# Transformer layer with convolution and attention branches, squared-ReLU MLP and embedding gate

A Trainium2 kernel in Tile, and a series of changes to it. Each change is traced through the code, then its result is given.

The kernel runs one transformer layer over 1056 columns. Its largest products use a seven-product Strassen-Winograd scheme in which helpers such as `half_w`, `load_w` and `part_t` split each operand into a float32r high part and a low part, and `products` issues three matmuls per term and `k`. `run` advances a body generator and, after each of its steps, every generator in `side`, so weight fetches, `prepare` and `mean_squares` are interleaved with the matmuls. In the up projection, `up_early` makes the first two products of sets 0 to 3 and `up_set` then makes the remaining products of every set. Tracked dependencies and slot releases order the work, while `tc.manual_schedule(engines=MM)` keeps ACT, PE, DVE and Pool in the order in which the code is written.

## The inputs

The reference program's inputs, by name, type and shape:

~~~text
x_prompt: float32 [1, 1024, 1024]
x_sample: float32 [1, 32, 1024]
p_prompt: float32 [1, 1, 1024, 256]
p_sample: float32 [1, 1, 32, 256]
cache_k: float32 [1, 1, 256, 8, 64]
cache_v: float32 [1, 1, 256, 8, 64]
cache_conv: float32 [1, 1, 2, 512]
g_mix: float32 [1, 1024]
w_in: float32 [1, 1024, 5120]
conv_w: float32 [1, 3, 512]
w_attn_out: float32 [1, 512, 1024]
w_conv_out: float32 [1, 512, 1024]
w_o: float32 [1, 1024, 1024]
g_ffn: float32 [1, 1024]
w_up: float32 [1, 1024, 4096]
w_down: float32 [1, 4096, 1024]
g_ple: float32 [1, 1024]
w_ple_gate: float32 [1, 1024, 1024]
w_ple: float32 [1, 256, 1024]
g_final: float32 [1024]
~~~

## The kernel

This version passes the check below. Parts that the changes do not touch are left out, as marked.

~~~python
from contextlib import ExitStack
from functools import partial
import concourse.bass as bass
import concourse.tile as tile
from concourse import mybir
from concourse.masks import make_identity
from concourse._compat import with_exitstack
F32 = mybir.dt.float32
F32R = mybir.dt.float32r
AF = mybir.ActivationFunctionType
ALU = mybir.AluOpType
PSUM = bass.MemoryType.PSUM
P = 128
D = 1024
KD = D // P
SEQ = 1024
DEC = 32
T = SEQ + DEC
TT = T // 3
NTT = 3
PAST = 256
NH = 8
HD = 64
SB = 512
CW = 512
PLE = 256
DFF = 4096
NSET_ = DFF // (2 * P)
EPS = 1e-6
HALVES = ("B11", "B21", "B22", "T1", "T2", "T3", "T4")
NBUF = 34
RB = 4
EB = 4
POOL_Y = (4, 5)
SHB = 4
AT1 = (10, 4, 6, 8, 12, 18)
AT2 = (0, 4, 6, 8, 10, 13)
NEARLY = 4
AT_IN = (4, 8, 10, 12, 14, 18)
READY = (8, 9, 10, 11, 12, 13)
CFILL = 4
ORDER = "LSAFBFG"
START = 2.5
MM = {mybir.EngineType.Activation, mybir.EngineType.PE, mybir.EngineType.DVE, mybir.EngineType.Pool}
@with_exitstack
# ... lines 46 to 51 left out
):
    nc = tc.nc
    cpool = ctx.enter_context(tc.tile_pool(name="cpool", bufs=1))
    bpool = ctx.enter_context(tc.tile_pool(name="bpool", bufs=NBUF))
    wraw = ctx.enter_context(tc.tile_pool(name="wraw", bufs=RB))
    wsp = ctx.enter_context(tc.tile_pool(name="wsp", bufs=2))
    dpool = ctx.enter_context(tc.tile_pool(name="dpool", bufs=1, space=bass.MemoryType.DRAM))
    def blk(name, dt=F32, shape=None):
        return bpool.tile(shape or [P, T], dt, tag="B", name=name)
    ts = [slice(t * TT, (t + 1) * TT) for t in range(NTT)]
    ident = cpool.tile([P, P], F32, name="ident")
    make_identity(nc, ident)
    ones = cpool.tile([P, P], F32, name="ones")
    nc.vector.memset(ones, 1.0)
    eps_t = cpool.tile([P, 1], F32, name="eps_t")
    nc.vector.memset(eps_t, EPS)
    keep = cpool.tile([P, DEC], F32, name="keep")
    drop = cpool.tile([P, DEC], F32, name="drop")
# ... lines 70 to 76 left out
    vecT = cpool.tile([P, 52], F32, name="vecT")
# ... lines 78 to 81 left out
    def raw_w(w, n, kb, name):
        raw = wraw.tile([P, kb, P], F32, tag="raw", name=f"raw_{name}")
        nc.sync.dma_start(raw, w[n])
        return raw
    def load_w(w, n, kb, name, raw=None):
        if raw is None:
            raw = raw_w(w, n, kb, name)
        hi = wsp.tile([P, kb, P], F32R, tag="whi", name=f"whi_{name}")
        lo = wsp.tile([P, kb, P], F32R, tag="wlo", name=f"wlo_{name}")
# ... lines 91 to 107 left out
    TH = T // 2
    TQ = TH // 2
    halves = [slice(0, TH), slice(TH, T)]
    quarters = [slice(t * TQ, (t + 1) * TQ) for t in range(4)]
    oper = {k: [None] * 4 for k in ("B11", "B12", "B21", "B22", "T1", "T2", "T3", "T4")}
    add, sub = ALU.add, ALU.subtract
    dve, pool = nc.vector.tensor_tensor, nc.gpsimd.tensor_tensor
    raws, ws, side = {}, {}, []
    wpool, pools, turn = [None], [], [0]
    spare_ps = []
    def group(name, n=TT):
# ... lines 119 to 122 left out
        return p_.tile([P, 384], F32, tag="g", name=name)[:, :n]
    def operand(k, j):
        oper[k][j] = d = blk(f"{k}_{j}", F32R, [P, 2, TH])
        return d
    def mix(out, a, g, b, op):
        nc.vector.scalar_tensor_tensor(out, a, g, b, op0=ALU.mult, op1=op)
    def part_t(k, j, src):
        d = operand(k, j)
        nc.scalar.copy(d[:, 0, :], src)
        dve(d[:, 1, :], src, d[:, 0, :].bitcast(F32), op=sub)
    def half_w(src, name):
        h = wpool[0].tile([P, 4, P], F32R, tag="sh", name=f"sh{name}", bufs=SHB)
        nc.scalar.copy(h, src)
        l = wpool[0].tile([P, 4, P], F32R, tag="sl", name=f"sl{name}", bufs=SHB)
        dve(l, src, h.bitcast(F32), op=sub)
        return h, l
    def even_odd(w):
        return [tuple(x[:, i::2, :] for x in w) for i in range(2)]
    def fetch_pair(s_, w, n):
        raws[s_] = [raw_w(w, i, KD, f"{s_}_{i - n}") for i in (n, n + 1)]
    def prepare_plain(s_, i):
        w = load_w(None, 0, KD, f"{s_}_{i}", raw=raws[s_][i])
        ws.setdefault(s_, {}).update(zip(("A21", "A22") if i else ("A11", "A12"), even_odd(w)))
    def prepare(s_, at=(6, 8, 10, 12, 14, 18), by=None):
        r1, r2 = raws.pop(s_)
        a11, a12, a21, a22 = r1[:, 0::2, :], r1[:, 1::2, :], r2[:, 0::2, :], r2[:, 1::2, :]
        by = by or pool
        s2, s3, s4 = (wpool[0].tile([P, 4, P], F32, tag="s", name=f"s{i}_{s_}", bufs=3) for i in (2, 3, 4))
        w = ws[s_] = {}
        def first():
            w.update(zip(("A11", "A12"), even_odd(load_w(None, 0, KD, f"{s_}", raw=r1))))
        def part(k, src):
            w[k] = half_w(src, f"{k}_{s_}")
        steps = {
            0: [partial(by, s3, a11, a21, op=sub)],
            1: [partial(by, a21, a21, a22, op=add)],
            2: [partial(by, s2, a21, a11, op=sub)],
            3: [partial(by, s4, s2, a12, op=sub)],
        }
        parts = [partial(part, k, x) for k, x in (("S1", a21), ("S2", s2), ("S3", s3), ("S4", s4), ("A22", a22))]
        for n, g in zip(at, [first] + parts):
            if g is not first or s_ not in held_p:
                steps.setdefault(n, []).append(g)
        for n in range(max(at) + 1):
            for f in steps.get(n, ()):
                f()
            yield
    held_p, c11 = {}, {}
    early_raw, early_w = {}, {}
    def early_fetch(s_, w, n):
        early_raw[s_] = raw_w(w, n, KD, f"e{s_}")
    def early_split(s_):
        early_w[s_] = even_odd(load_w(None, 0, KD, f"e{s_}", raw=early_raw.pop(s_)))
    def early_first(s_, t):
        p_ = early_ps[s_, t] = products(f"e{s_}_{t}", ((early_w[s_][0], "B11"),), quarters[t])
        nc.scalar.copy(held_p[s_][:, quarters[t]], p_)
    def early_second(s_, t):
        p_ = early_ps.pop((s_, t))
        products("", ((early_w[s_][1], "B21"),), quarters[t], p_)
        return p_
    early_ps = {}
    def products(name, terms, c, p_=None, ks=range(4), first=None, last=True):
        new = p_ is None if first is None else first
        if p_ is None:
            p_ = group(f"ps_{name}", TQ)
        n = 0
        for (wh, wl), b in terms:
            for k in ks:
                o, z = oper[b][k], last and n == len(ks) * len(terms) - 1
                on = dict(skip_group_check=not (new and last))
                nc.tensor.matmul(p_, wh[:, k, :], o[:, 0, c], start=new and n == 0, stop=False, **on)
                nc.tensor.matmul(p_, wh[:, k, :], o[:, 1, c], start=False, stop=False, **on)
                nc.tensor.matmul(p_, wl[:, k, :], o[:, 0, c], start=False, stop=z, **on)
                n += 1
        return p_
    def seven(s_, m1, m2, last, after=None):
        after = after or {}
        w = ws.pop(s_)
        u2, s5 = ([wpool[0].tile([P, TQ], F32, tag=k, name=f"{k}_{s_}{t}") for t in range(2)] for k in ("u2", "s5"))
        q = [(t, quarters[t], quarters[2 + t]) for t in range(2)]
        x, z = [None] * 2, [None] * 2
        def product(a, b, t, on=None):
            return products(f"{a}{s_}_{t}", ((w[a], b),), quarters[t], on)
        def done(k):
            after.get(k, int)()
        if s_ in held_p:
            p1 = [held_p[s_][:, quarters[t]] for t in range(2)]
# ... lines 210 to 218 left out
        else:
            p1 = [wpool[0].tile([P, TQ], F32, tag="p1", name=f"p1_{s_}{t}") for t in range(2)]
# ... lines 221 to 232 left out
            for t, a, b in q:
                dve(m1[:, a], product("A12", "B21", t), p1[t], op=add)
                yield
            done("11")
        for t, a, b in q:
            product("S3", "T3", t, x[t])
            if s_ in held_p:
                dve(u2[t], u2[t], p1[t], op=add)
            dve(m2[:, b], x[t], s5[t], op=sub)
            yield
        done("22")
        for t, a, b in q:
            product("S4", "B22", t, z[t])
            dve(m1[:, b], u2[t], z[t], op=sub)
            yield
        done("12")
        for t, a, b in q:
            product("A22", "T4", t, x[t])
            if s_ in held_p:
                dve(m2[:, a], x[t], p1[t], op=add)
                last(m2, a)
            else:
                last(m2, a, x[t])
            yield
            if t == 0:
                done("near")
        held_p.pop(s_, None)
        done("21")
    def after(n, *gens):
        for _ in range(n):
            yield
        for g in gens:
            yield from g
    def call(f, *a):
        f(*a)
        yield
    def run(body):
        for _ in body:
            for g in list(side):
                if next(g, g) is g:
                    side.remove(g)
    goff = (3 * SB + 3 * CW) // P
    coff = 3 * SB // P
    SETS = [("g", 0), ("g", 2)] + [(nm, 0) for nm in ("cc", "cx", "cb", "q", "k", "v")] + [("g", 8)]
# ... lines 277 to 279 left out
    def load_x(h, c):
        for j in range(4):
            nc.sync.dma_start(
                xw[h][j][:, :, c], xf[2 * j : 2 * j + 2, :, h * TH + c.start : h * TH + c.stop].rearrange("e p t -> p e t")
            )
# ... lines 285 to 291 left out
    def fetch_in(s_):
        nm, n = SETS[s_]
        fetch_pair(f"i{s_}", w_in, base[nm] + n)
    fetch_in(1)
    rows = []
    def load_rows(i):
        n = P if i < 8 else DEC
        if i < 3:
            rows.append(blk(f"xr{i}", shape=[P, D]))
        nc.sync.dma_start(rows[i % 3][:n, :], xr_[i * P : i * P + n, :])
    gps = ctx.enter_context(tc.tile_pool(name="gps", bufs=2, space=PSUM))
    tps = ctx.enter_context(tc.tile_pool(name="tps1", bufs=2, space=PSUM))
    c_in = ExitStack()
    wpool[0] = c_in.enter_context(tc.tile_pool(name="ipool", bufs=2))
    ips = c_in.enter_context(tc.tile_pool(name="ips", bufs=4, space=PSUM))
    pools[:] = [ips, gps, ips]
    rs = blk("rs")
    ssq = cpool.tile([P, 9], F32, name="ssq")
    rst = cpool.tile([P, 9], F32, name="rst")
# ... lines 311 to 318 left out
    def sums_x():
        x = [dict(x11=xw[0][j][:, 0, :], x21=xw[0][j][:, 1, :], x12=xw[1][j][:, 0, :], x22=xw[1][j][:, 1, :]) for j in range(4)]
        g = [(gmix[:, 2 * j : 2 * j + 1], gmix[:, 2 * j + 1 : 2 * j + 2]) for j in range(4)]
        def scaled_t3(j):
            nc.scalar.activation(x[j]["x12"], x[j]["x12"], AF.Copy, scale=g[j][0])
            mix(x[j]["x22"], x[j]["x22"], g[j][1], x[j]["x12"], sub)
        def t1(j):
            mix(x[j]["x12"], x[j]["x11"], g[j][0], x[j]["x12"], sub)
        def t2(j):
            mix(x[j]["x11"], x[j]["x11"], g[j][0], x[j]["x22"], add)
        def t4(j):
            mix(x[j]["x21"], x[j]["x21"], g[j][1], x[j]["x11"], sub)
        def parts(k, js):
            for j in js:
                part_t(k, j, x[j][{"T1": "x12", "T2": "x11", "T3": "x22", "T4": "x21"}[k]])
        def each(f, js=range(4)):
            for j in js:
                f(j)
        near, far = (0, 1), (2, 3)
        each(scaled_t3, near)
        yield
        each(scaled_t3, far)
        each(t1)
        yield
        for k in ("T1", "T3"):
            parts(k, near)
            yield
            parts(k, far)
# ... lines 347 to 349 left out
        yield
        parts("T2", near)
        each(t4, near)
        yield
        parts("T2", far)
# ... lines 355 to 357 left out
        yield
        parts("T4", near)
        yield
        parts("T4", far)
    def spread(r9, dst, q0):
        w = min(3 * P, T - q0 * P)
        pr = tps.tile([P, 512], F32, tag="tp", name="pr")
        for i in range(q0, q0 + 3):
            n = P if i < 8 else DEC
            dg = cpool.tile([P, P], F32, tag="dg", name="dg", bufs=3)
            nc.vector.tensor_scalar(dg, ident, r9[:, i : i + 1], None, op0=ALU.mult)
            nc.tensor.matmul(pr[:, (i - q0) * P : (i - q0) * P + n], ones, dg[:, :n], start=True, stop=True)
        if dst is not None:
            nc.scalar.copy(dst[:, q0 * P : q0 * P + w], pr[:, :w])
# ... lines 372 to 388 left out
    gd = dpool.tile([16, P, T], F32, name="gd")
    NSET = DFF // (2 * P)
    NCH = 2
    NP_ = NSET // NCH
    md_ = {(k, c): dpool.tile([NP_, P, T // 2], F32, name=f"md{k}{c}") for k in HALVES for c in range(NCH)}
    def md(k, s_):
        return md_[k, s_ // NP_][s_ % NP_]
    sqd = dpool.tile([P, T], F32, name="sqd")
    xd = dpool.tile([KD, P, T], F32, name="xd")
    xe = dpool.tile([KD, P, T], F32, name="xe")
    td = [dpool.tile([KD // 2, P, T // 2], F32, name=f"td{k}") for k in range(4)]
    qd = dpool.tile([4, P, 2, SEQ], F32, name="qd")
    kd = dpool.tile([4, 2, P, SEQ], F32, name="kd")
    vd = dpool.tile([4, 2, P, 8 * P], F32, name="vd")
    cvd = dpool.tile([4, 2, P, T], F32, name="cvd")
    ed = dpool.tile([KD, P, T], F32, name="ed")
# ... lines 405 to 407 left out
    qsT, ksT, vsT = ([cpool.tile(sh, F32, name=f"{nm}s{p}") for p in range(4)] for nm, sh in (("q", [P, DEC]), ("k", [P, DEC]), ("v", [P, P])))
    for p_ in range(4):
        nc.gpsimd.memset(vsT[p_], 0.0)
    vlast = cpool.tile([64, 4, 2, 4], F32, name="vlast")
    def feed(units):
        got = {}
        def fetch(upto):
            for i in range(len(units)):
                if i <= upto and i not in got:
                    got[i] = units[i][0]()
        fetch(1)
        w = units[0][1](got[0])
        yield
        for i, (_, _, body, (at, ahead), then) in enumerate(units):
            it, n, last = body(w), 0, i + 1 == len(units)
            while True:
                if n == at:
                    fetch(i + ahead)
                if n == then and not last:
                    w = units[i + 1][1](got[i + 1])
                size = next(it, it)
                if size is it:
                    break
                n += 1
                yield size
    def scaled(m, by=None):
        if by is None:
            dve(m, m, rs, op=ALU.mult)
        else:
            nc.vector.scalar_tensor_tensor(m, m, by, rs, op0=ALU.mult, op1=ALU.mult)
    def keys_or_queries(nm, p, m):
        scaled(m, HD**-0.5 if nm == "q" else None)
# ... lines 440 to 455 left out
    def values(p, m):
# ... lines 457 to 466 left out
        pt = tps.tile([P, 4, P], F32, tag="tp", name=f"pts_v{p}")
# ... lines 468 to 472 left out
        for q0 in (0, 4):
            pt = tps.tile([P, 4, P], F32, tag="tp", name=f"pt_v{p}_{q0}")
# ... lines 475 to 483 left out
    def conv_in(nb, m):
# ... lines 485 to 492 left out
        e = cpool.tile([P, 4], F32, tag="ce", name=f"ce{nb}", bufs=2)
        s = cpool.tile([P, 2], F32, tag="cs", name=f"cs{nb}", bufs=2)
# ... lines 495 to 499 left out
        yield
        mix(y[:, 1:], u[:, : T - 1], w1, y[:, 1:], add)
        nc.vector.tensor_scalar(s, e[:, 0:2], w0, None, op0=ALU.mult)
        mix(s, e[:, 1:3], w1, s, add)
        yield
        mix(y[:, 2:], u[:, : T - 2], w0, y[:, 2:], add)
        mix(y[:, SEQ : SEQ + 2], e[:, 2:4], w2, s, add)
        yield
    def conv_gate(nb, m):
# ... lines 509 to 527 left out
    def follow(nm, n, ms, wait=0):
        gens = []
        for p, m in zip((n, n + 1), ms):
# ... lines 531 to 537 left out
            else:
                gens.append({"cx": conv_in, "cb": conv_gate, "g": gate_done}[nm](p, m))
        side.extend([after(wait, gens[0]), after(wait + {"v": 6, "cx": 8, "cb": 7, "g": 3}.get(nm, 1), gens[1])])
    def first_gates():
        m, late = [blk(f"sg{n}") for n in range(2)], []
# ... lines 543 to 588 left out
    def copy_of(m, c, src):
        nc.scalar.copy(m[:, c], src)
# ... lines 591 to 602 left out
    def gate_fetch_(n):
        return raw_w(w_in, goff + n, KD, f"g{n}")
    def gate_parts(n, raw):
        return even_odd(load_w(None, 0, KD, f"g{n}", raw=raw))
    plan, hooks = [], {}
    graw, gw, gsg = {}, {}, {}
    def hook(i, *fs):
        hooks.setdefault(i, []).extend(fs)
    def put(gen, size, count):
        plan.extend([(size, partial(next, gen, None))] * count)
    def gate_fetch(n):
        graw[n] = gate_fetch_(n)
    def gate_split(n):
        gw[n] = gate_parts(n, graw.pop(n))
    def gate_pieces(n, t):
        if n not in gsg:
            gsg[n] = blk(f"sg{n}")
        yield from gate_group(n, gw[n], gsg[n], t)
    def gate_store(n):
        nc.sync.dma_start(gd[n], gsg.pop(n))
# ... lines 623 to 646 left out
    def p_fetch():
        for f in range(2):
            praw.append(blk(f"pr{f}"))
            nc.sync.dma_start(praw[f], pT[f])
# ... lines 651 to 658 left out
    def embed_fetch(g):
        raw = ew[g] = wraw.tile([P, 8, P], F32, tag="raw", name=f"raw_pw{g}")
        nc.sync.dma_start(raw.rearrange("p (n k) c -> p n k c", k=2), w_ple[4 * g : 4 * g + 4].rearrange("n p k c -> p n k c"))
    def embed_split(g):
        ew[g] = load_w(None, 0, 8, f"pw{g}", raw=ew[g])
# ... lines 664 to 685 left out
    def queries(p, j, c):
        q = live["q", p, j, c] = apool.tile([P, 2, 256], F32R, tag="Q", name=f"q{p}{j}{c}", bufs=3)
# ... lines 688 to 691 left out
    def scores(p, j, i):
        q, kk = live["q", p, j, i // 2], st["k", p, j]
        L = P * (i + 1)
        nh = 1 if L <= 512 else 2
        W = L // nh
        z = zps.tile([P, 2, 512], F32, tag="z", name=f"z{p}{j}{i}")
# ... lines 698 to 704 left out
        r = apool.tile([P, SEQ], F32, tag="R", name=f"r{p}{j}{i}", bufs=4)
# ... lines 706 to 708 left out
    def earlier(a, fill):
        n = a.shape[-1]
        nc.gpsimd.affine_select(
            a, a, pattern=[[-1, n]], compare_op=ALU.is_gt, fill=fill, base=0, channel_multiplier=1
        )
    def remains(r, L):
        rev = r[:, L - 1 :: -1] if L == r.shape[-1] else r[:, :L][:, ::-1]
        nc.vector.tensor_tensor_scan(rev, rev, rev, 1.0, ALU.mult, ALU.bypass)
    def sticks(s, r, L):
        remains(r, L)
        nc.vector.tensor_tensor(s[:, : L - 1], s[:, : L - 1], r[:, 1:L], op=ALU.mult)
    def weigh(p, j, i):
        remains(*live[p, j, i])
    def turned(shape, name):
        late_ps.append(late_ps.pop(0))
        return late_ps[-1].tile(shape, F32, tag="tp", name=name)
    def flip(p, j, i):
# ... lines 726 to 728 left out
        if u == 0:
            live["A"] = [[None, None], [None, None]]
            for s_ in range(2):
# ... lines 732 to 734 left out
                for hl in range(2):
                    if nblk == 4:
                        a = blk(f"at{nm}{hl}{s_}", F32R, [P, 4, 256])
                    else:
                        a = apool.tile([P, 2, 256], F32R, tag="A2", name=f"at{nm}{hl}{s_}", bufs=2)
                    live["A"][hl][s_] = a
        A = live["A"]
# ... lines 742 to 758 left out
    def gather(p, j, c):
        A = live.pop(("A", p, j, c))
# ... lines 761 to 773 left out
        lo = tpool.tile([64, 256], F32, tag="avl", name=f"avl{p}{j}{c}", bufs=2)
# ... lines 775 to 778 left out
    def split_into(h, l, src, parts):
        for c in parts:
            nc.scalar.copy(h[:, c], src[:, c])
            nc.vector.tensor_tensor(l[:, c], src[:, c], h[:, c].bitcast(F32), op=ALU.subtract)
    def conv_part(i):
        for j, to in enumerate((ch, cl)):
            r = blk(f"cv{i}{j}", F32R)
            nc.sync.dma_start(r.bitcast(F32), cvd[i, j])
            to.append(r)
# ... lines 788 to 796 left out
    def branch_high(b):
        nm, n = b
        hi = wsp.tile([P, 4, P], F32R, tag="whi", name=f"whi_o{nm}{n}")
        nc.scalar.copy(hi, fetched[b][0])
        made[b] = hi
    def branch_low(b):
        nm, n = b
        lo = wsp.tile([P, 4, P], F32R, tag="wlo", name=f"wlo_o{nm}{n}")
        dve(lo, fetched[b][0], made[b].bitcast(F32), op=sub)
        made[b] = made[b], lo
    def gate_ready(b):
        return b[1] + (8 if b[0] == "c" else 0) in READY
    def branch_scale(b):
        if gate_ready(b):
            return
        sg = fetched[b][1]
        dve(sg, sg, rs, op=ALU.mult)
    def branch_sigmoid(b):
        if gate_ready(b):
            return
        nc.scalar.activation(fetched[b][1], fetched[b][1], AF.Sigmoid)
# ... lines 818 to 823 left out
    def branch_post(b, t):
        sg = fetched[b][1][:, ts[t]]
        dve(mg[b[1]][:, ts[t]] if b[0] == "c" else sg, made.pop((b, t)), sg, op=ALU.mult)
    def merge_add(n, c):
        dve(mg[n][:, c], mg[n][:, c], fetched["a", n][1][:, c], op=add)
    def merge_high(n, c):
        if len(mh) == n:
            mh.append(blk(f"mh{n}", F32R))
            ml.append(blk(f"ml{n}", F32R))
        nc.scalar.copy(mh[n][:, c], mg[n][:, c])
    def merge_low(n, c):
        dve(ml[n][:, c], mg[n][:, c], mh[n][:, c].bitcast(F32), op=sub)
    cw = {}
    def conv_high(n):
        w = cw[n] = blk(f"cw{n}", F32R, [P, 2, 4, P])
        nc.scalar.copy(w[:, 0], fetched["c", n][0])
        if not gate_ready(("c", n)):
            dve(fetched["c", n][1], fetched["c", n][1], rs, op=ALU.mult)
    def conv_low(n):
        w = cw[n]
        dve(w[:, 1], fetched["c", n][0], w[:, 0].bitcast(F32), op=sub)
    def conv_gates(n):
        branch_sigmoid(("c", n))
        mg.append(fetched["c", n][1])
# ... lines 848 to 880 left out
    SEQ_B = [("c", CFILL)]
# ... lines 882 to 931 left out
    LK = PAST + DEC
# ... lines 933 to 940 left out
    def sample_keys():
        for p in range(4):
            nc.scalar.copy(sampled[1][p // 2][:, p % 2, PAST:], ksT[p])
# ... lines 944 to 962 left out
    def ahead(n):
        while n > 0:
            fill(done + min(n, 1))
            n -= 1
            yield
# ... lines 968 to 995 left out
    tpool = c_att.enter_context(tc.tile_pool(name="tpool", bufs=2))
    zps = c_att.enter_context(tc.tile_pool(name="zps", bufs=1, space=PSUM))
    aps = c_att.enter_context(tc.tile_pool(name="aps", bufs=2, space=PSUM))
    late_ps = [tps, aps]
    apool = c_att.enter_context(tc.tile_pool(name="apool", bufs=2))
    pools[:] = [gps]
    osT = tpool.tile([P, 4, DEC], F32, tag="os", name="osT", bufs=1)
# ... lines 1003 to 1042 left out
    SAMPLE_AT = {4: 1, 8: 1, 9: 1, 10: 1, 11: 1, 12: 1, 14: 1}
    nf = ORDER.count("F")
    LAST = len(steps)
    def blocks_at(n):
        return steps[n][2] + 1 if 0 <= n < LAST else 0
# ... lines 1048 to 1080 left out
    with tc.manual_schedule(engines=MM):
# ... lines 1082 to 1085 left out
        for n in range(LAST + 3):
# ... lines 1087 to 1098 left out
            for op in ORDER:
                if op == "S" and n < LAST:
                    scores(*steps[n])
                    if n == LAST - 1:
                        zf = zps.tile([P, 2, 512], F32, tag="z", name="zf")
# ... lines 1104 to 1135 left out
    gps2 = ctx.enter_context(tc.tile_pool(name="gps2", bufs=4, space=PSUM))
    c_mlp = ExitStack()
    fpool = wpool[0] = c_mlp.enter_context(tc.tile_pool(name="fpool", bufs=2))
    pools[:] = [gps, gps2, gps2]
    turn[0] = 0
    def row_rms(src, r9, blocks, name, square=False):
        ps = tps.tile([P, 512], F32, tag="tp", name=f"ps_{name}")
        for i in blocks:
            m = P if i < 8 else DEC
            nc.tensor.matmul(ps[:m, i : i + 1], src[:, i * P : i * P + m], ones[:, 0:1], start=True, stop=True)
        b0, b1 = blocks[0], min(8, blocks[-1] + 1)
        for m, a, b in ((P, b0, b1), (DEC, 8, blocks[-1] + 1)):
            if a >= b:
                continue
            if square:
                nc.vector.tensor_scalar(r9[:m, a:b], ps[:m, a:b], 1.0 / D, EPS, op0=ALU.mult, op1=ALU.add)
            else:
                nc.scalar.activation(r9[:m, a:b], ps[:m, a:b], AF.Sqrt, bias=eps_t[:m], scale=1.0 / D)
        nc.vector.reciprocal(r9[:, b0 : blocks[-1] + 1], r9[:, b0 : blocks[-1] + 1])
    def inv_rms(src, r, name, square=False):
        r9 = cpool.tile([P, 9], F32, name=f"r9{name}")
# ... lines 1157 to 1160 left out
    x1 = []
    ssq1 = blk("ssq1")
    rs2 = None
    def operands(n):
# ... lines 1165 to 1171 left out
    def sums(j, e, o):
# ... lines 1173 to 1177 left out
        mix(t1, x11, ge, x12, ALU.subtract)
        mix(t2, x22, go, t1, ALU.add)
        mix(x22, x22, go, x12, ALU.subtract)
        mix(x21, x21, go, t2, ALU.subtract)
        return {"T1": t1, "T2": t2, "T3": x22, "T4": x21}
    raw_t = [None] * (KD // 2)
    def fetch_t(j, pair):
        t_ = blk(f"rt{j}{pair}", F32, [P, 2, TH])
        for i in range(2):
            nc.sync.dma_start(t_[:, i, :], td[2 * pair + i][j])
        raw_t[j] = raw_t[j] or {}
        raw_t[j].update({f"T{2 * pair + i + 1}": t_[:, i, :] for i in range(2)})
    def part_raw(k, j):
        part_t(k, j, raw_t[j][k])
    def fetch_up(s_):
        fetch_pair(f"u{s_}", w_up, 2 * s_)
    def early_up(s_):
        early_fetch(f"u{s_}", w_up, 2 * s_)
    wo, xs = {}, {}
    def wo_fetch(n):
        xs[n] = blk(f"xr{n}")
        wo[n] = raw_w(w_o, n, KD, f"wo{n}")
        nc.sync.dma_start(xs[n], xf[n])
    def wo_high(n):
        hi = wsp.tile([P, KD, P], F32R, tag="whi", name=f"whi_wo{n}")
        nc.scalar.copy(hi, wo[n])
        wo[n] = wo[n], hi
    def wo_low(n):
        raw, hi = wo[n]
        lo = wsp.tile([P, KD, P], F32R, tag="wlo", name=f"wlo_wo{n}")
        dve(lo, raw, hi.bitcast(F32), op=sub)
        wo[n] = hi, lo
    def wo_group(n, t, ks, ps=None):
        if ps is None:
            ps = wo[n, t] = group(f"ps_wo{n}_{t}")
        (hi, lo), c = wo[n], ts[t]
        for k in ks:
            nc.tensor.matmul(ps, hi[:, k, :], mh[k][:, c], start=k == 0, stop=False, skip_group_check=True)
            nc.tensor.matmul(ps, hi[:, k, :], ml[k][:, c], start=False, stop=False, skip_group_check=True)
            nc.tensor.matmul(ps, lo[:, k, :], mh[k][:, c], start=False, stop=k == KD - 1, skip_group_check=True)
    def wo_post(n, t):
        dve(xs[n][:, ts[t]], wo.pop((n, t)), xs[n][:, ts[t]], op=add)
    def wo_after(n):
        x1.append(xs[n])
        nc.sync.dma_start(xd[n], xs[n])
        operands(n)
        q = ssq1 if n == 0 else blk(f"sq{n}")
        nc.scalar.square(q, xs[n])
        if n:
            (dve if n == KD - 1 else pool)(ssq1, ssq1, q, op=add)
    def wo_sums(n):
        if n % 2 and n < KD - 1:
            for k, src in sums(n // 2, x1[n - 1], x1[n]).items():
                nc.sync.dma_start(td["T1 T2 T3 T4".split().index(k)][n // 2], src)
    def output_projection():
        for n in range(KD):
# ... lines 1234 to 1239 left out
            else:
                early_split("u0")
            if n == 0:
                branch_post(("a", KD - 1), 2)
# ... lines 1244 to 1259 left out
            wo_group(n, 1, range(KD))
            wo_post(n, 0)
            wo_sums(n - 1)
            wo_group(n, 2, range(KD))
            wo_post(n, 1)
        wo_post(KD - 1, 2)
        early_split("u1")
        wo_after(KD - 1)
    def mean_squares():
        nonlocal rs2
        ss = blk("ssb")
        nc.sync.dma_start(ss, sqd)
        for _ in range(8):
            yield
        rs2 = blk("rs2")
        for c in ts:
            ps = tps.tile([P, 512], F32, tag="tp", name=f"ps_ms{c.start}")[:, :TT]
            nc.tensor.matmul(ps, ones, ss[:, c], start=True, stop=True)
            nc.vector.tensor_scalar(rs2[:, c], ps, 1.0 / D, EPS, op0=ALU.mult, op1=ALU.add)
            yield
            yield
        for i in range(0, T, 132):
            nc.vector.reciprocal(rs2[:, i : i + 132], rs2[:, i : i + 132])
            yield
    bh, bl = [None] * KD, [None] * KD
    def relu2(m, c, src=None):
        nc.scalar.activation(m[:, c], m[:, c] if src is None else src, AF.Relu)
    def square(m, c):
        nc.scalar.square(m[:, c], m[:, c])
    def mid_sums(s_, m1, m2):
        a, b = halves
        ta, tb = blk(f"ta{s_}", F32, [P, 2, TH]), blk(f"tb{s_}", F32, [P, 2, TH])
        dve(ta[:, 0, :], m1[:, a], m1[:, b], op=sub)
        nc.sync.dma_start(md("T1", s_), ta[:, 0, :])
        dve(m1[:, b], m2[:, b], m1[:, b], op=sub)
        nc.sync.dma_start(md("T3", s_), m1[:, b])
        dve(ta[:, 1, :], m1[:, b], m1[:, a], op=add)
        nc.sync.dma_start(md("T2", s_), ta[:, 1, :])
        yield
        dve(tb[:, 0, :], m2[:, a], ta[:, 1, :], op=sub)
        nc.sync.dma_start(md("T4", s_), tb[:, 0, :])
    def up_early():
        order = [("P", 0), ("P", 1), ("C", 0), ("C", 1), ("P", 2), ("C", 2), ("P", 3), ("C", 3)]
        splits = {("C", 0): 2, ("C", 1): 3}
        for k, i in order:
            s_ = f"u{i}"
            if k == "P":
                if i % 2 == 0:
                    pair, out = (blk(f"{c}{i}", F32, [P, 2, TH]) for c in ("pe", "ce"))
                held_p[s_], c11[i] = pair[:, i % 2, :], out[:, i % 2, :]
            for t in range(2):
                if k == "P":
                    early_first(s_, t)
                else:
                    p_ = early_second(s_, t)
                    relu2(c11[i], quarters[t], p_)
                if t == 1 and (k, i) in splits:
                    early_split(f"u{splits[k, i]}")
                yield
            if k == "C":
                nc.scalar.square(c11[i], c11[i])
                nc.sync.dma_start(md("B11", i), c11.pop(i))
    def up_set(s_):
        m1, m2 = blk(f"m1_{s_}"), blk(f"m2_{s_}")
        if s_ < NEARLY:
            nc.sync.dma_start(m1[:, halves[0]], md("B11", s_))
        sums_ = mid_sums(s_, m1, m2)
        def done(m, i, c, key):
            square(m, halves[c])
            nc.sync.dma_start(md(key, s_), m[:, halves[c]])
        def c11():
            relu2(m1, halves[0])
            done(m1, 0, 0, "B11")
        def c22():
            relu2(m2, halves[1])
            done(m2, 1, 1, "B22")
        def c12():
            relu2(m1, halves[1])
            square(m1, halves[1])
        def c21():
            done(m2, 1, 0, "B21")
            if s_ < NEARLY:
                next(sums_)
                side.append(after(1, sums_))
            else:
                next(sums_, None)
        ends = {"11": c11, "22": c22, "12": c12, "21": c21}
        if s_ >= NEARLY:
            ends["near"] = partial(next, sums_)
        return seven(f"u{s_}", m1, m2, relu2, ends)
    SEVEN = (
        ("P1", "A11", "B11"), ("P2", "A12", "B21"), ("P5", "S1", "T1"), ("P6", "S2", "T2"),
        ("P7", "S3", "T3"), ("P4", "A22", "T4"), ("P3", "S4", "B22"),
    )
    ND = NCH * 7 * 4
    dws, opd, mraw, sw, dt_ = {}, {}, {}, {}, {}
    def unit(u):
        c, r = divmod(u, 28)
        i, n2 = divmod(r, 4)
        return c, i, n2
    def quarter_w(to, a, b, c, n2):
        n = 2 * n2 + a
        nc.sync.dma_start(to, w_down[n, b][:, c * NP_ : (c + 1) * NP_, :])
    def fetch_w(u):
        c, i, n2 = unit(u)
        k = SEVEN[i][0]
        raw = dws[u] = wraw.tile([P, NP_, P], F32, tag="raw", name=f"raw_dn{u}")
        a, b = {"P2": (0, 1), "P5": (1, 1), "P4": (1, 1), "P3": (0, 1)}.get(k, (0, 0))
        quarter_w(raw, a, b, c, n2)
        if k == "P5":
            sw[n2] = swp.tile([P, T], F32, tag="sw", name=f"sw{u}")
            quarter_w(sw[n2][:, : NP_ * P].rearrange("p (k n) -> p k n", n=P), 1, 0, c, n2)
        elif k == "P7":
            dws[u] = raw, wraw.tile([P, NP_, P], F32, tag="raw", name=f"raw_dn{u}b")
            quarter_w(dws[u][1], 1, 0, c, n2)
    def sum_w(u):
# ... lines 1376 to 1385 left out
        else:
            dve(s, s, raw, op=add if k == "P5" else sub)
            dws[u] = s
    def high_w(u):
        hi = wsp.tile([P, NP_, P], F32R, tag="whi", name=f"whi_dn{u}")
        nc.scalar.copy(hi, dws[u])
        dws[u] = dws[u], hi
    def low_w(u):
        raw, hi = dws[u]
        lo = wsp.tile([P, NP_, P], F32R, tag="wlo", name=f"wlo_dn{u}")
        dve(lo, raw, hi.bitcast(F32), op=sub)
        dws[u] = hi, lo
    def fetch_mid(v):
        c, i, j = unit(v)
        mraw[v] = blk(f"mr{v}", F32, [P, 2, TH])
        nc.sync.dma_start(mraw[v], md_[SEVEN[i][2], c][2 * j : 2 * j + 2].rearrange("s p t -> p s t"))
    def fetch_mids(a, b):
        for v in range(a, b):
            fetch_mid(v)
    def high_mid(v):
        h = blk(f"fh{v}", F32R, [P, 2, TH])
        nc.scalar.copy(h, mraw[v])
        opd[v] = h
    def low_mid(v):
        l = blk(f"fl{v}", F32R, [P, 2, TH])
        dve(l, mraw.pop(v), opd[v].bitcast(F32), op=sub)
        opd[v] = opd[v], l
# ... lines 1413 to 1417 left out
    def held(k, n2):
        return dt_[k][n2 // 2][:, n2 % 2, :]
    later = []
    def settle(n=1):
        for _ in range(min(n, len(later))):
            later.pop(0)()
    def fetch_x(c, n, h):
        if c < NCH - 1:
            e = dp.tile([P, TH], F32, tag="e", name=f"e{c}{n}{h}", bufs=EB)
# ... lines 1427 to 1432 left out
    def into_x(c, n, h, src, e):
        (dve if c == NCH - 1 else pool)(src, src, rs2[:, halves[h]], op=ALU.mult)
        def whole():
            dve(e, e, src, op=add)
            if c < NCH - 1:
                nc.sync.dma_start(xe[n][:, halves[h]], e)
            else:
                q = dp.tile([P, TH], F32, tag="q", name=f"q{n}{h}", bufs=2)
# ... lines 1441 to 1444 left out
    def squares(n, h, q):
        if not seen:
            seen["ssq2"] = blk("ssq2")
        s2 = seen["ssq2"][:, halves[h]]
        if h in seen:
            dve(s2, s2, q, op=add)
        else:
            nc.vector.tensor_copy(s2, q)
        seen[h] = True
    def norm_late(n, c):
        g = gple[:, n : n + 1]
# ... lines 1456 to 1460 left out
    def down_unit(u):
# ... lines 1462 to 1465 left out
        e = None
        ends = {"P2": (0, 0), "P7": (1, 1), "P4": (1, 0), "P3": (0, 1)}.get(k)
        if ends:
            n, h = 2 * n2 + ends[0], ends[1]
            e = fetch_x(c, n, h)
        if k in ("P1", "P5", "P6"):
            d = state({"P1": "b1", "P5": "b5", "P6": "b6"}[k], n2)
        elif k in ("P2", "P7"):
            d = dp.tile([P, TH], F32, tag="e", name=f"c{u}", bufs=EB)
# ... lines 1475 to 1503 left out
    PASSES = ((0, 1, 2, 3, 4, 5, 6, 7), (6, 7, 0, 1, 2, 3, 4, 5), (4, 5, 1, 2, 3, 0, 6, 7))
    todo = [(t, n) for t, ns in enumerate(PASSES) for n in ns]
    KEPT = {(1, 1), (1, 2), (1, 3), (2, 7)}
    SPLITS = [(0, n) for n in range(KD)] + [(1, n) for n in range(6)] + [(2, 0), (2, 6), (2, 7)]
    rf = cpool.tile([P, 9], F32, name="rf")
    nc.vector.memset(rf, 1.0)
    r9 = cpool.tile([P, 9], F32, name="r9n2")
    nc.vector.memset(r9, 1.0)
    praws, pws, ems, pgs = {}, {}, {}, {}
    LW = T - 2 * 3 * P
    lr = tt[2]
    LB = LW // 3
    def ple_fetch(i):
        if i < len(SPLITS):
            praws[i] = raw_w(w_ple_gate, SPLITS[i][1], KD, f"pg{i}")
    def ple_high(i):
# ... lines 1520 to 1523 left out
        else:
            hi = wsp.tile([P, KD, P], F32R, tag="whi", name=f"whi_pg{i}")
            lo = wsp.tile([P, KD, P], F32R, tag="wlo", name=f"wlo_pg{i}")
        nc.scalar.copy(hi, praws[i])
        pws[n] = hi, lo
    def ple_low(i):
        hi, lo = pws[SPLITS[i][1]]
        dve(lo, praws.pop(i), hi.bitcast(F32), op=sub)
    def embedding(u):
        if u < len(todo):
            t, n = todo[u]
            e = ems[u] = swp.tile([P, T], F32, tag="sw", name=f"em{u}")
            nc.sync.dma_start(e[:, tt[t]], ed[n][:, tt[t]])
    def gate_of(u):
        t, n = todo[u]
        pgs[u] = group(f"ps_pg{u}", 384)[:, : tt[t].stop - tt[t].start]
        gemm(pgs[u], pws[n], 0, bh, bl, tt[t], (1, 3, 5, 7, 0, 2, 4, 6))
    def tile_g(name, t):
        return lpool.tile([P, 384], F32, tag="g", bufs=5, name=name)[:, : tt[t].stop - tt[t].start]
# ... lines 1543 to 1548 left out
    def post_b(u):
        t, n = todo[u]
        g, xx = gs.pop(u), x1[n][:, tt[t]]
        dve(g, ems.pop(u)[:, tt[t]], g, op=ALU.mult)
        pool(xx, xx, g, op=add)
    def post_c(u, by=pool):
        t, n = todo[u]
        xx, ssq = x1[n][:, tt[t]], seen["ssq3"][:, tt[t]]
        if n == PASSES[t][0]:
            nc.scalar.square(ssq, xx)
        else:
            q = tile_g(f"pq{u}", t)
            nc.scalar.square(q, xx)
            by(ssq, ssq, q, op=add)
    def put_y(n, t):
        xx, g = x1[n][:, tt[t]], gfin[:, n : n + 1]
        nc.vector.scalar_tensor_tensor(xx, xx, g, seen["rsf"][:, tt[t]], op0=ALU.mult, op1=ALU.mult)
        nc.sync.dma_start(y_main[n][:, tt[t]], xx)
    def diagonals(r9, q0):
        dgs = []
        for i in range(q0, q0 + 3):
            dg = cpool.tile([P, P], F32, tag="dg", name="dg", bufs=3)
# ... lines 1571 to 1573 left out
    def everywhere(dst, q0):
        w = min(3 * P, T - q0 * P)
        pr = tps.tile([P, 512], F32, tag="tp", name="pr")
        for i, dg in zip(range(q0, q0 + 3), seen["dg"]):
            n = P if i < 8 else DEC
            nc.tensor.matmul(pr[:, (i - q0) * P : (i - q0) * P + n], ones, dg[:, :n], start=True, stop=True)
        nc.scalar.copy(dst[:, q0 * P : q0 * P + w], pr[:, :w])
    def rows_into(ps, src, first, last):
        for i in range(3):
            nc.tensor.matmul(
                ps[:LB, i : i + 1], src[:, i * LB : (i + 1) * LB], ones[:, 0:1], start=first and i == 0, stop=last and i == 2,
                skip_group_check=True,
            )
    def last_rows(ps):
        rl = cpool.tile([P, 3], F32, name="rl")
        nc.scalar.activation(rl[:LB, :], ps[:LB, 0:3], AF.Sqrt, bias=eps_t[:LB], scale=1.0 / D)
        nc.vector.reciprocal(rl[:LB, :], rl[:LB, :])
        pr = tps.tile([P, 512], F32, tag="tp", name="prl")[:, :LW]
        for i in range(3):
            dg = cpool.tile([P, P], F32, tag="dg", name="dgl", bufs=3)
            if i == 1:
                nc.scalar.activation(dg[:LB, :LB], ident[:LB, :LB], AF.Copy, scale=rl[:LB, i : i + 1])
            else:
                nc.vector.tensor_scalar(dg[:LB, :LB], ident[:LB, :LB], rl[:LB, i : i + 1], None, op0=ALU.mult)
            nc.tensor.matmul(pr[:, i * LB : (i + 1) * LB], ones[:LB, :], dg[:LB, :LB], start=True, stop=True)
        return pr
    def busy(n):
        ps = tps.tile([P, 512], F32, tag="tp", name="ps_busy")
        for _ in range(n):
            nc.tensor.matmul(ps[:, :P], ones, ones, start=True, stop=True)
    def finish(u):
        n = KD - 1
# ... lines 1606 to 1612 left out
        dve(g_, ems.pop(u)[:, lr], g_, op=ALU.mult)
        dve(xx, xx, g_, op=add)
        q = tile_g("ql", 2)
        dve(q, xx, xx, op=ALU.mult)
        ps = tps.tile([P, 512], F32, tag="tp", name="ps_last")
        rows_into(ps, seen["ssq3"][:, lr], True, False)
        rows_into(ps, before_, False, False)
        rows_into(ps, q, False, True)
        busy(2)
        for i in (0, 6):
# ... lines 1623 to 1628 left out
        for n0, bs in ((0, (1, 2, 3)), (4, POOL_Y), (3, (0, 6, 7))):
            tiles[n0] = y = blk(f"yl{n0}", F32, [P, 3, LW])
            for j, i in enumerate(bs):
                o, xi = y[:, j, :], x1[i][:, lr]
                if i in POOL_Y:
                    pool(o, xi, rsf, op=ALU.mult)
                elif i < KD - 1:
                    dve(o, xi, pr, op=ALU.mult)
# ... lines 1637 to 1663 left out
    POSTS = {3: (0,), 4: (1, 2), 5: (3, 4), 6: (5,)}
    CLOSE = {4: (0,), 5: (1, 2), 6: (3, 4), 7: (5,)}
# ... lines 1666 to 1668 left out
    with tc.manual_schedule(engines=MM):
        def all_t():
            o, e = x1[-1], x1[-2]
            raw_t[KD // 2 - 1] = sums(KD // 2 - 1, e, o)
            yield
            for i, k in enumerate(("T1", "T2", "T3", "T4")):
                for j in (3, 0, 1, 2):
                    part_raw(k, j)
                    if i == 1 and j < 3:
                        fetch_t(j, 1)
                    yield
        for j in range(KD // 2 - 1):
            fetch_t(j, 0)
        early_up(2)
        early_up(3)
        seq = [4, 0, 5, 1, 6, 2, 7, 3] + list(range(8, NSET))
        side += [all_t(), after(1, call(fetch_up, seq[0])), after(3, prepare(f"u{seq[0]}", AT1, dve)), after(7, call(fetch_up, seq[1]))]
        run(up_early())
        x1.clear()
        nc.sync.dma_start(sqd, ssq1)
        side.append(after(120, mean_squares()))
        for i_, s_ in enumerate(seq):
            if i_ + 1 < NSET:
                nx = f"u{seq[i_ + 1]}"
                side.append(after(6, prepare(nx, AT2, dve)) if seq[i_ + 1] < NEARLY else prepare(nx))
            if i_ + 2 < NSET:
                side.append(after(5, call(fetch_up, seq[i_ + 2])))
            if s_ == NSET - 1:
                side.append(after(1, call(fetch_w, 0), call(fetch_mids, 0, 4), call(fetch_w, 1)))
                side.extend(after(5 + 2 * v, call(high_mid, v), call(low_mid, v)) for v in range(4))
                side.append(after(8, call(fetch_mids, 4, 6), call(high_w, 0), call(low_w, 0), call(fetch_w, 2)))
            run(up_set(s_))
        while side:
            run(range(1))
        c_mlp.close()
        swp = ctx.enter_context(tc.tile_pool(name="swp", bufs=4))
        c_down = ExitStack()
        dp = c_down.enter_context(tc.tile_pool(name="dp", bufs=1))
        x1 += [None] * KD
        LASTP = ND - 4
        for u in range(ND):
# ... lines 1710 to 1735 left out
            settle(1 + (u >= LASTP) + (u >= LASTP + 2))
            next(body)
            if v < ND:
                low_mid(v)
# ... lines 1740 to 1745 left out
            def go():
                for f in fs:
                    f()
# ... lines 1749 to 1757 left out
        lpool = ctx.enter_context(tc.tile_pool(name="lpool", bufs=2))
# ... lines 1759 to 1786 left out
def kernel(**inputs):
# ... lines 1788 to 1795 left out
    def by_feature(v):
        return v.reshape(-1, P).T
    def blocks(w):
        k, n = w.shape
        return w.reshape(k // P, P, n // P, P).transpose(2, 1, 0, 3)
# ... lines 1801 to 1824 left out
    for name, v in data.items():
        v = arrays[f"in_{name}_dram"] = _np.ascontiguousarray(v)
        args[name] = nc.dram_tensor(
            f"in_{name}_dram", v.shape, _mybir.dt.from_np(v.dtype), kind="ExternalInput"
        ).ap()
    for name, shape in outs.items():
        args[name] = nc.dram_tensor(f"out_{name}_dram", shape, F32, kind="ExternalOutput").ap()
# ... lines 1832 to 1847 left out
~~~

## The check

Each version is built for the chip and then run in the instruction-level simulator with its race detector on. The run must end, and the outputs must be finite and agree with the reference within bounds. A version can fail by a data race (a PSUM bank conflict among them), a semaphore race, a deadlock, NaN or inf, wrong values, a read of memory that it has not written, or a refusal by the build. The simulator fills memory that was never written with NaN and refuses most reads of bytes that still belong to an earlier tile. Tile gives a tile its slot at its first write; tiles of one tag take their slots in the order in which the code first writes them, while other ready work may be reordered; a deadlock over slots is found when the kernel is built.

## Change 1, to the kernel above

~~~diff
--- before.py
+++ after.py
@@ -34,7 +34,6 @@
 POOL_Y = (4, 5)
 SHB = 4
 AT1 = (10, 4, 6, 8, 12, 18)
-AT2 = (0, 4, 6, 8, 10, 13)
 NEARLY = 4
 AT_IN = (4, 8, 10, 12, 14, 18)
 READY = (8, 9, 10, 11, 12, 13)
@@ -393,7 +392,6 @@
     md_ = {(k, c): dpool.tile([NP_, P, T // 2], F32, name=f"md{k}{c}") for k in HALVES for c in range(NCH)}
     def md(k, s_):
         return md_[k, s_ // NP_][s_ % NP_]
-    sqd = dpool.tile([P, T], F32, name="sqd")
     xd = dpool.tile([KD, P, T], F32, name="xd")
     xe = dpool.tile([KD, P, T], F32, name="xe")
     td = [dpool.tile([KD // 2, P, T // 2], F32, name=f"td{k}") for k in range(4)]
@@ -1267,14 +1265,10 @@
         wo_after(KD - 1)
     def mean_squares():
         nonlocal rs2
-        ss = blk("ssb")
-        nc.sync.dma_start(ss, sqd)
-        for _ in range(8):
-            yield
         rs2 = blk("rs2")
         for c in ts:
             ps = tps.tile([P, 512], F32, tag="tp", name=f"ps_ms{c.start}")[:, :TT]
-            nc.tensor.matmul(ps, ones, ss[:, c], start=True, stop=True)
+            nc.tensor.matmul(ps, ones, ssq1[:, c], start=True, stop=True)
             nc.vector.tensor_scalar(rs2[:, c], ps, 1.0 / D, EPS, op0=ALU.mult, op1=ALU.add)
             yield
             yield
@@ -1685,12 +1679,10 @@
         side += [all_t(), after(1, call(fetch_up, seq[0])), after(3, prepare(f"u{seq[0]}", AT1, dve)), after(7, call(fetch_up, seq[1]))]
         run(up_early())
         x1.clear()
-        nc.sync.dma_start(sqd, ssq1)
-        side.append(after(120, mean_squares()))
+        side.append(after(110, mean_squares()))
         for i_, s_ in enumerate(seq):
             if i_ + 1 < NSET:
-                nx = f"u{seq[i_ + 1]}"
-                side.append(after(6, prepare(nx, AT2, dve)) if seq[i_ + 1] < NEARLY else prepare(nx))
+                side.append(prepare(f"u{seq[i_ + 1]}", by=dve if seq[i_ + 1] < NEARLY else None))
             if i_ + 2 < NSET:
                 side.append(after(5, call(fetch_up, seq[i_ + 2])))
             if s_ == NSET - 1:
~~~

The change removes the `sqd` round trip so that `mean_squares` reads `ssq1` directly, ten steps earlier, and prepares sets below `NEARLY` on `dve` without delay at the default steps. Two things are to be checked: whether the `NBUF` slots of tag "B" suffice while `ssq1` stays live, and whether each "s" slot that `prepare` writes is released by instructions that its engine's order lets finish first.

`oper` holds seven operands of four "B" tiles, 28, through the up sets. The two `pe` pairs and `ssq1` make 31 of `NBUF = 34`. `m1`, `m2` and `ta` take the rest, and `tb` reuses the slot of `m1`. `rs2` comes at step 110, in set 9, when the `pe` pairs are gone, so the slots suffice.

Tag "s" has `bufs=3`, and `seq` runs sets 0, 5, 1. Set 0 is in `held_p`, so five products of two quarters remain: ten steps. `prepare` of set 5 starts with set 0, so its S2, S3 and S4 parts, at steps 10, 12 and 14, fall on steps 0, 2 and 4 of set 5. `prepare` of set 1 starts on `dve` at step 0 of set 5. Its `s3` and `s2`, at steps 0 and 2, take the two slots freed by then.

At step 3, `s4` of set 1 needs the slot of `s4` of set 5, whose last reader, `dve(l, src, h.bitcast(F32), op=sub)`, comes at step 4. `MM` keeps the DVE in written order, so the write waits for a reader queued behind it.

Verdict: it deadlocks.

Result: the version deadlocked.

~~~text
DeadlockException: Deadlock detected!
Tile raw_u6_1_10313 (needed by I-10314, InstDMACopy from kernel.py::83) is waiting for a slot of tag 'raw' of pool 'wraw' (bufs=4); all of that tag's slots are held by raw_u1_0_10119, raw_u1_1_10121, raw_u5_1_9871, raw_u6_0_10311.
Tile s4_u1_10228 (needed by I-10280, InstTensorTensor from kernel.py::167) is waiting for a slot of tag 's' of pool 'fpool' (bufs=3); all of that tag's slots are held by s2_u1_10226, s3_u1_10227, s4_u5_10038.
If the tiles on a line above must be live at the same time, raise bufs= for their tag or give some of them another tag.
  line 1824, in kernel: with _tile.TileContext(nc) as tc:
~~~

## Change 2, to the kernel above

~~~diff
--- before.py
+++ after.py
@@ -34,7 +34,6 @@
 POOL_Y = (4, 5)
 SHB = 4
 AT1 = (10, 4, 6, 8, 12, 18)
-AT2 = (0, 4, 6, 8, 10, 13)
 NEARLY = 4
 AT_IN = (4, 8, 10, 12, 14, 18)
 READY = (8, 9, 10, 11, 12, 13)
@@ -154,10 +153,10 @@
         def part(k, src):
             w[k] = half_w(src, f"{k}_{s_}")
         steps = {
-            0: [partial(by, s3, a11, a21, op=sub)],
-            1: [partial(by, a21, a21, a22, op=add)],
-            2: [partial(by, s2, a21, a11, op=sub)],
-            3: [partial(by, s4, s2, a12, op=sub)],
+            0: [partial(pool, s3, a11, a21, op=sub)],
+            1: [partial(pool, a21, a21, a22, op=add)],
+            2: [partial(pool, s2, a21, a11, op=sub)],
+            3: [partial(pool, s4, s2, a12, op=sub)],
         }
         parts = [partial(part, k, x) for k, x in (("S1", a21), ("S2", s2), ("S3", s3), ("S4", s4), ("A22", a22))]
         for n, g in zip(at, [first] + parts):
@@ -1313,7 +1312,7 @@
                 else:
                     p_ = early_second(s_, t)
                     relu2(c11[i], quarters[t], p_)
-                if t == 1 and (k, i) in splits:
+                if t == 0 and (k, i) in splits:
                     early_split(f"u{splits[k, i]}")
                 yield
             if k == "C":
@@ -1689,8 +1688,7 @@
         side.append(after(120, mean_squares()))
         for i_, s_ in enumerate(seq):
             if i_ + 1 < NSET:
-                nx = f"u{seq[i_ + 1]}"
-                side.append(after(6, prepare(nx, AT2, dve)) if seq[i_ + 1] < NEARLY else prepare(nx))
+                side.append(prepare(f"u{seq[i_ + 1]}", by=dve if seq[i_ + 1] < NEARLY else None))
             if i_ + 2 < NSET:
                 side.append(after(5, call(fetch_up, seq[i_ + 2])))
             if s_ == NSET - 1:
~~~

The change puts the sums of `prepare` on `pool` for every set, starts early sets' preparation at once with the default steps, and moves `early_split` in `up_early` to the first quarter. Two things are to be checked: whether the "whi" and "wlo" slots taken by `early_split` come free without a circular wait, and whether each "s" slot rewritten by `prepare` comes free without one.

`wsp` has `bufs=2`, and the halves of sets 0 and 1 hold both slots of "whi" and "wlo" when `up_early` starts. At `("C", 0)`, `t == 0`, `early_split("u2")` needs the slots of set 0, last read by the matmuls of `early_second("u0", 1)` one step later. Besides these halves, those need only B21 and a PSUM group that `nc.scalar.copy(held_p[s_][:, quarters[t]], p_)` has already read. Nothing written after the split feeds them, so PE reaches them and frees the slots. At `("C", 1)` set 3 waits for set 1 in the same one-way manner.

Tag "s" has three slots. Held set 0 takes ten steps, five products of two quarters, so the S4 part of set 5 (step 14) falls on step 4 of set 5. `s4` of set 1 is written at step 3, by `pool`. It waits for `nc.scalar.copy(h, src)` and a `dve` subtraction, on other queues. ACT and DVE first read a sum of set 1 in its S1 part at step 8, so both readers run and the slot is released.

Verdict: it passes the check.

Result: the version passed the check.

## Change 3, to the kernel above

~~~diff
--- before.py
+++ after.py
@@ -33,9 +33,9 @@
 EB = 4
 POOL_Y = (4, 5)
 SHB = 4
-AT1 = (10, 4, 6, 8, 12, 18)
-AT2 = (0, 4, 6, 8, 10, 13)
+AT1 = (5, 4, 6, 8, 10, 12)
 NEARLY = 4
+AT2 = (4, 6, 8, 10, 12, 15)
 AT_IN = (4, 8, 10, 12, 14, 18)
 READY = (8, 9, 10, 11, 12, 13)
 CFILL = 4
@@ -393,7 +393,6 @@
     md_ = {(k, c): dpool.tile([NP_, P, T // 2], F32, name=f"md{k}{c}") for k in HALVES for c in range(NCH)}
     def md(k, s_):
         return md_[k, s_ // NP_][s_ % NP_]
-    sqd = dpool.tile([P, T], F32, name="sqd")
     xd = dpool.tile([KD, P, T], F32, name="xd")
     xe = dpool.tile([KD, P, T], F32, name="xe")
     td = [dpool.tile([KD // 2, P, T // 2], F32, name=f"td{k}") for k in range(4)]
@@ -1263,18 +1262,13 @@
             wo_group(n, 2, range(KD))
             wo_post(n, 1)
         wo_post(KD - 1, 2)
-        early_split("u1")
         wo_after(KD - 1)
     def mean_squares():
         nonlocal rs2
-        ss = blk("ssb")
-        nc.sync.dma_start(ss, sqd)
-        for _ in range(8):
-            yield
         rs2 = blk("rs2")
         for c in ts:
             ps = tps.tile([P, 512], F32, tag="tp", name=f"ps_ms{c.start}")[:, :TT]
-            nc.tensor.matmul(ps, ones, ss[:, c], start=True, stop=True)
+            nc.tensor.matmul(ps, ones, ssq1[:, c], start=True, stop=True)
             nc.vector.tensor_scalar(rs2[:, c], ps, 1.0 / D, EPS, op0=ALU.mult, op1=ALU.add)
             yield
             yield
@@ -1300,7 +1294,7 @@
         nc.sync.dma_start(md("T4", s_), tb[:, 0, :])
     def up_early():
         order = [("P", 0), ("P", 1), ("C", 0), ("C", 1), ("P", 2), ("C", 2), ("P", 3), ("C", 3)]
-        splits = {("C", 0): 2, ("C", 1): 3}
+        splits = {("P", 0): 1, ("C", 1): 2, ("P", 2): 3}
         for k, i in order:
             s_ = f"u{i}"
             if k == "P":
@@ -1313,7 +1307,7 @@
                 else:
                     p_ = early_second(s_, t)
                     relu2(c11[i], quarters[t], p_)
-                if t == 1 and (k, i) in splits:
+                if t == 0 and (k, i) in splits:
                     early_split(f"u{splits[k, i]}")
                 yield
             if k == "C":
@@ -1338,15 +1332,8 @@
             square(m1, halves[1])
         def c21():
             done(m2, 1, 0, "B21")
-            if s_ < NEARLY:
-                next(sums_)
-                side.append(after(1, sums_))
-            else:
-                next(sums_, None)
-        ends = {"11": c11, "22": c22, "12": c12, "21": c21}
-        if s_ >= NEARLY:
-            ends["near"] = partial(next, sums_)
-        return seven(f"u{s_}", m1, m2, relu2, ends)
+            next(sums_, None)
+        return seven(f"u{s_}", m1, m2, relu2, {"11": c11, "22": c22, "12": c12, "near": partial(next, sums_), "21": c21})
     SEVEN = (
         ("P1", "A11", "B11"), ("P2", "A12", "B21"), ("P5", "S1", "T1"), ("P6", "S2", "T2"),
         ("P7", "S3", "T3"), ("P4", "A22", "T4"), ("P3", "S4", "B22"),
@@ -1681,18 +1668,15 @@
             fetch_t(j, 0)
         early_up(2)
         early_up(3)
-        seq = [4, 0, 5, 1, 6, 2, 7, 3] + list(range(8, NSET))
-        side += [all_t(), after(1, call(fetch_up, seq[0])), after(3, prepare(f"u{seq[0]}", AT1, dve)), after(7, call(fetch_up, seq[1]))]
+        side += [all_t(), after(1, call(fetch_up, 0)), after(3, prepare("u0", AT1)), after(7, call(fetch_up, 1))]
         run(up_early())
         x1.clear()
-        nc.sync.dma_start(sqd, ssq1)
-        side.append(after(120, mean_squares()))
-        for i_, s_ in enumerate(seq):
-            if i_ + 1 < NSET:
-                nx = f"u{seq[i_ + 1]}"
-                side.append(after(6, prepare(nx, AT2, dve)) if seq[i_ + 1] < NEARLY else prepare(nx))
-            if i_ + 2 < NSET:
-                side.append(after(5, call(fetch_up, seq[i_ + 2])))
+        side.append(after(14, mean_squares()))
+        for s_ in range(NSET):
+            if s_ + 1 < NSET:
+                side.append(prepare(f"u{s_ + 1}", AT2) if s_ + 1 < NEARLY else prepare(f"u{s_ + 1}"))
+            if s_ + 2 < NSET:
+                side.append(after(5, call(fetch_up, s_ + 2)))
             if s_ == NSET - 1:
                 side.append(after(1, call(fetch_w, 0), call(fetch_mids, 0, 4), call(fetch_w, 1)))
                 side.extend(after(5 + 2 * v, call(high_mid, v), call(low_mid, v)) for v in range(4))
~~~

The change runs the up sets in plain order, retimes `prepare` and the `early_split` calls, and lets `mean_squares` read `ssq1` without the `sqd` round trip. Two things are to be checked: whether the five `half_w` pieces of each set can pass through `SHB` slots without a circular wait, and whether the "B" slots suffice while `ssq1` stays live into the first sets.

`half_w` takes "sh" and "sl" slots in the order S1, S2, S3, S4, A22. With `AT1` after three steps, set 0 takes them at steps 7, 9, 11, 13 and 15 of `up_early`. The fifth waits for the S1 product of set 0, which needs S1, T1 (made by step 4) and PSUM groups that earlier `relu2` calls read; PE reaches it without A22. A held set has five products of two quarters, ten steps. `AT2` puts the pieces of set 1 at steps 6 and 8 of set 0 and 0, 2 and 5 of set 1. The products that free their slots are all issued before those steps.

The 28 tiles of `oper`, two `pe` pairs and `ssq1` make 31 "B" slots. `m1` and `m2` of set 1 make 33, and `rs2`, at step 14 overall, 34. The third `ssq1` matmul comes at step 18, the ninth of set 1. `near` writes `ta` just after it, into the slot that `ssq1` leaves; `tb` later takes that of `m1`. These "B" waits all point backwards.

Verdict: it passes the check.

Result: the version passed the check.

## Change 4, to the kernel above

~~~diff
--- before.py
+++ after.py
@@ -1267,14 +1267,10 @@
         wo_after(KD - 1)
     def mean_squares():
         nonlocal rs2
-        ss = blk("ssb")
-        nc.sync.dma_start(ss, sqd)
-        for _ in range(8):
-            yield
         rs2 = blk("rs2")
         for c in ts:
             ps = tps.tile([P, 512], F32, tag="tp", name=f"ps_ms{c.start}")[:, :TT]
-            nc.tensor.matmul(ps, ones, ss[:, c], start=True, stop=True)
+            nc.tensor.matmul(ps, ones, ssq1[:, c], start=True, stop=True)
             nc.vector.tensor_scalar(rs2[:, c], ps, 1.0 / D, EPS, op0=ALU.mult, op1=ALU.add)
             yield
             yield
~~~

The change makes `mean_squares` multiply `ones` with `ssq1` directly instead of loading `ss` from `sqd`, and drops the eight steps spent on that load. Two things are to be checked: whether `ssq1` holds the complete, unmodified sum when the matmuls read it, and whether the `NBUF` slots of tag "B" suffice while `ssq1` stays live until then.

`wo_after` squares `xs[0]` into `ssq1`, then adds `q` in place, on `pool` for n = 1 to 6 and on `dve` for n = 7. `output_projection` ends with `wo_after(KD - 1)`, so that last add is written before `up_early` starts. The store into `sqd` and the three matmuls over `ts` only read `ssq1`, and the tracked read-after-write dependency holds the matmuls behind the last add. They see the same complete sum that the store copies.

The last accessor of `ssq1` is now the third matmul, more than 120 steps into the sets. `oper` keeps 28 "B" tiles, and the two `pe` pairs and `ssq1` make 31 of 34. `m1`, `m2` and `ta` take three. `tb` is written after `ta[:, 1, :]`, when only issued stores still hold `m1`, so it takes that slot. Sets 0 to 3 take ten steps and others fourteen, so step 120 lies in set 9, when the `pe` pairs are gone: 28, `ssq1`, `rs2` and four set tiles make exactly 34.

Verdict: it passes the check.

Result: the version passed the check.

## Change 5, on top of change 4

~~~diff
--- before.py
+++ after.py
@@ -393,7 +393,6 @@
     md_ = {(k, c): dpool.tile([NP_, P, T // 2], F32, name=f"md{k}{c}") for k in HALVES for c in range(NCH)}
     def md(k, s_):
         return md_[k, s_ // NP_][s_ % NP_]
-    sqd = dpool.tile([P, T], F32, name="sqd")
     xd = dpool.tile([KD, P, T], F32, name="xd")
     xe = dpool.tile([KD, P, T], F32, name="xe")
     td = [dpool.tile([KD // 2, P, T // 2], F32, name=f"td{k}") for k in range(4)]
@@ -1335,8 +1334,7 @@
         def c21():
             done(m2, 1, 0, "B21")
             if s_ < NEARLY:
-                next(sums_)
-                side.append(after(1, sums_))
+                side.append(after(2, sums_))
             else:
                 next(sums_, None)
         ends = {"11": c11, "22": c22, "12": c12, "21": c21}
@@ -1681,12 +1679,10 @@
         side += [all_t(), after(1, call(fetch_up, seq[0])), after(3, prepare(f"u{seq[0]}", AT1, dve)), after(7, call(fetch_up, seq[1]))]
         run(up_early())
         x1.clear()
-        nc.sync.dma_start(sqd, ssq1)
-        side.append(after(120, mean_squares()))
+        side.append(after(110, mean_squares()))
         for i_, s_ in enumerate(seq):
             if i_ + 1 < NSET:
-                nx = f"u{seq[i_ + 1]}"
-                side.append(after(6, prepare(nx, AT2, dve)) if seq[i_ + 1] < NEARLY else prepare(nx))
+                side.append(prepare(f"u{seq[i_ + 1]}", by=dve if seq[i_ + 1] < NEARLY else None))
             if i_ + 2 < NSET:
                 side.append(after(5, call(fetch_up, seq[i_ + 2])))
             if s_ == NSET - 1:
~~~

The change drops `sqd`, starts `mean_squares` earlier, defers both steps of `mid_sums` for sets below `NEARLY`, and prepares those sets on `dve` at once with the default steps. Two things are to be checked: whether the "B" slots suffice while `m1`, `m2` and `ssq1` stay live, and whether each "s" slot written by `prepare` is released by instructions that its engine's order lets finish first.

The 28 operand tiles of `oper`, two `pe` pairs and `ssq1` take 31 of 34 "B" slots. After set 0, `m1` and `m2` stay live until `after(2, sums_)` runs in set 5: `ta` at step 2 takes the last slot, and `tb` at step 3 takes that of `m1`. Set 5 first writes its own `m1` in the A12 loop, which opens the last eight of its fourteen steps. This place holds.

"s" has three slots. Set 0 is held and takes ten steps, five products of two quarters. The `prepare` of set 5 began with set 0, so its S4 part (step 14) is written at step 4 of set 5. The `prepare` of set 1 begins with set 5, on `dve`: `s3` at step 0, `s2` at step 2, `s4` at step 3. The first two use slots freed by the S2 and S3 parts. The third waits for the `dve` subtraction at step 4. `MM` keeps the DVE in written order, so this subtraction cannot overtake the waiting write: a deadlock.

Verdict: it deadlocks.

Result: the version deadlocked.

~~~text
DeadlockException: Deadlock detected!
Tile raw_u6_1_10313 (needed by I-10314, InstDMACopy from kernel.py::84) is waiting for a slot of tag 'raw' of pool 'wraw' (bufs=4); all of that tag's slots are held by raw_u1_0_10119, raw_u1_1_10121, raw_u5_1_9871, raw_u6_0_10311.
Tile s4_u1_10220 (needed by I-10280, InstTensorTensor from kernel.py::168) is waiting for a slot of tag 's' of pool 'fpool' (bufs=3); all of that tag's slots are held by s2_u1_10218, s3_u1_10219, s4_u5_10038.
If the tiles on a line above must be live at the same time, raise bufs= for their tag or give some of them another tag.
  line 1824, in kernel: with _tile.TileContext(nc) as tc:
~~~

## Change 6, to the kernel above

~~~diff
--- before.py
+++ after.py
@@ -34,7 +34,6 @@
 POOL_Y = (4, 5)
 SHB = 4
 AT1 = (10, 4, 6, 8, 12, 18)
-AT2 = (0, 4, 6, 8, 10, 13)
 NEARLY = 4
 AT_IN = (4, 8, 10, 12, 14, 18)
 READY = (8, 9, 10, 11, 12, 13)
@@ -1313,7 +1312,7 @@
                 else:
                     p_ = early_second(s_, t)
                     relu2(c11[i], quarters[t], p_)
-                if t == 1 and (k, i) in splits:
+                if t == 0 and (k, i) in splits:
                     early_split(f"u{splits[k, i]}")
                 yield
             if k == "C":
@@ -1689,8 +1688,7 @@
         side.append(after(120, mean_squares()))
         for i_, s_ in enumerate(seq):
             if i_ + 1 < NSET:
-                nx = f"u{seq[i_ + 1]}"
-                side.append(after(6, prepare(nx, AT2, dve)) if seq[i_ + 1] < NEARLY else prepare(nx))
+                side.append(prepare(f"u{seq[i_ + 1]}", by=dve if seq[i_ + 1] < NEARLY else None))
             if i_ + 2 < NSET:
                 side.append(after(5, call(fetch_up, seq[i_ + 2])))
             if s_ == NSET - 1:
~~~

The change moves the `early_split` calls in `up_early` from the second quarter to the first, and prepares sets below `NEARLY` on `dve` at once with the default steps. Two things are to be checked: whether each "s" slot that `prepare` writes is released by instructions that its engine's order lets finish first, and whether the "whi" and "wlo" slots for `early_split` come free without a circular wait.

`prepare` writes `s3`, `s2` and `s4` at steps 0, 2 and 3 into the three slots of tag "s". Its S2, S3 and S4 parts read them last, at steps 10, 12 and 14. Set 5 is prepared from the start of set 0, which is held and has five products of two quarters, ten steps. The parts of set 5 thus fall on steps 0, 2 and 4 of set 5. Set 1 is prepared from step 0 of set 5, on `dve`. Two of its sums find freed slots, but `s4` at step 3 needs the slot that `s4` of set 5 keeps until the subtraction in `half_w` at step 4. Both are DVE instructions in written order under `MM`: the write waits for the read, and the read is queued behind the write.

For "whi" and "wlo", `early_split("u2")` at `("C", 0)`, `t == 0`, waits only for the PE matmuls of `early_second("u0", 1)`, which depend on nothing written after it; set 3 waits likewise for set 1. Those slots come free, but the DVE stops at `s4`.

Verdict: it deadlocks.

Result: the version deadlocked.

~~~text
DeadlockException: Deadlock detected!
Tile raw_u6_1_10315 (needed by I-10316, InstDMACopy from kernel.py::83) is waiting for a slot of tag 'raw' of pool 'wraw' (bufs=4); all of that tag's slots are held by raw_u1_0_10121, raw_u1_1_10123, raw_u5_1_9873, raw_u6_0_10313.
Tile s4_u1_10230 (needed by I-10282, InstTensorTensor from kernel.py::167) is waiting for a slot of tag 's' of pool 'fpool' (bufs=3); all of that tag's slots are held by s2_u1_10228, s3_u1_10229, s4_u5_10040.
If the tiles on a line above must be live at the same time, raise bufs= for their tag or give some of them another tag.
  line 1830, in kernel: with _tile.TileContext(nc) as tc:
~~~
